# A change to a kernel

A Trainium2 kernel in Tile for eight cores. Each change is traced through the code before it is run; then its result is given, and at the end why.

## The inputs

From the reference program:

~~~python
D_MODEL = 1024
BATCH = 1
SEQ = 512
DEPTH = 1
CHUNK = 64
QBLOCK = 128
A_HEADS = 8
A_HEAD_DIM = 64
A_WIDTH = A_HEADS * A_HEAD_DIM
KV_RANK = 128
IDX_HEADS = 8
IDX_DIM = 64
IDX_TOPK_MAX = 256
IDX_W_SCALE = (IDX_HEADS ** -0.5) * (IDX_DIM ** -0.5)
ATTN_SCALE = A_HEAD_DIM ** -0.5
NUM_BUCKETS = 32
MAX_DISTANCE = 128
B_HEADS = 4
B_KEY_DIM = 128
B_VAL_DIM = 128
B_WIDTH = B_HEADS * B_VAL_DIM
B_FDIM = B_HEADS * B_KEY_DIM
COL_AQ = A_WIDTH
COL_CKV = KV_RANK
COL_IQ = IDX_HEADS * IDX_DIM
COL_IK = IDX_DIM
COL_IW = IDX_HEADS
COL_HQ = B_FDIM
COL_HF = B_FDIM
COL_HI = B_WIDTH
COL_HG = B_WIDTH
IN_WIDTH = COL_AQ + COL_CKV + COL_IQ + COL_IK + COL_IW + COL_HQ + COL_HF + COL_HI + COL_HG
N_EXPERTS = 64
TOP_K = 8
N_GROUPS = 8
TOPK_GROUPS = 4
EXPERT_DIM = 256
SHARED_DIM = 256
ROUTED_SCALE = 2.5
MOE_BLOCK = 512
DEEPNORM_ALPHA = (2 * DEPTH) ** 0.25
DEEPNORM_BETA = (8 * DEPTH) ** -0.25
kernel_name = "hybrid_dsa_hgrn2_moe_deepnorm_adaln"
def setup_float32(seed: int = 0) -> dict:
    key = jax.random.key(0)
    ks = jax.random.split(key, 26)
    L, D = DEPTH, D_MODEL
    nrm = jax.random.normal
    f32 = jnp.float32
    return {
        "x": nrm(ks[0], (BATCH, SEQ, D), f32),
        "c": nrm(ks[1], (BATCH, D), f32),
        "w_ada": nrm(ks[2], (L, D, 6 * D), f32) * (0.1 * D ** -0.5),
        "b_ada": nrm(ks[3], (L, 6 * D), f32) * 0.02,
        "w_in": nrm(ks[4], (L, D, IN_WIDTH), f32) * D ** -0.5,
        "kv_norm_g": 1.0 + 0.02 * nrm(ks[5], (L, KV_RANK), f32),
        "w_uk": nrm(ks[6], (L, A_HEADS, A_HEAD_DIM, KV_RANK), f32) * KV_RANK ** -0.5,
        "w_uv": nrm(ks[7], (L, A_HEADS, KV_RANK, A_HEAD_DIM), f32) * (DEEPNORM_BETA * KV_RANK ** -0.5),
        "rel_bias": nrm(ks[8], (NUM_BUCKETS, A_HEADS), f32) * 0.5,
        "hgrn_lb": nrm(ks[9], (L, B_FDIM), f32),
        "gnorm_g": 1.0 + 0.02 * nrm(ks[10], (L, B_VAL_DIM), f32),
        "w_out": nrm(ks[11], (L, D, D), f32) * (DEEPNORM_BETA * D ** -0.5),
        "ln1_g": 1.0 + 0.02 * nrm(ks[12], (L, D), f32),
        "ln1_b": 0.02 * nrm(ks[13], (L, D), f32),
        "w_router": nrm(ks[14], (L, D, N_EXPERTS), f32) * D ** -0.5,
        "router_bias": 0.01 * nrm(ks[15], (L, N_EXPERTS), f32),
        "w_gate": nrm(ks[16], (L, N_EXPERTS, D, EXPERT_DIM), f32) * D ** -0.5,
        "w_up": nrm(ks[17], (L, N_EXPERTS, D, EXPERT_DIM), f32) * D ** -0.5,
        "w_down": nrm(ks[18], (L, N_EXPERTS, EXPERT_DIM, D), f32) * (DEEPNORM_BETA * EXPERT_DIM ** -0.5),
        "ws_gate": nrm(ks[19], (L, D, SHARED_DIM), f32) * D ** -0.5,
        "ws_up": nrm(ks[20], (L, D, SHARED_DIM), f32) * D ** -0.5,
        "ws_down": nrm(ks[21], (L, SHARED_DIM, D), f32) * (DEEPNORM_BETA * SHARED_DIM ** -0.5),
        "ln2_g": 1.0 + 0.02 * nrm(ks[22], (L, D), f32),
        "ln2_b": 0.02 * nrm(ks[23], (L, D), f32),
    }
def setup_float32(seed=0):
    import zlib
    import numpy as np
    out = dict(_drawn_inputs(seed))
    spreads = {}
    factors = {'kv_norm_g': 5.013, 'gnorm_g': 2.901, 'ln2_g': 2.823, 'ln2_b': 2.909}
    for name, (base, spread) in spreads.items():
        noise = np.random.default_rng([zlib.crc32(name.encode()), seed]).standard_normal(out[name].shape)
        drawn = base * np.exp(spread * noise) if base else spread * noise
        out[name] = __import__('jax').numpy.asarray(drawn.astype(out[name].dtype))
    for name, factor in factors.items():
        out[name] = (out[name] * factor).astype(out[name].dtype)
    return out
def setup_inputs():
    return {k: jnp.asarray(v).astype(jnp.bfloat16) for k, v in setup_float32(0).items()}
~~~

## The kernel

This version passes the check below.

~~~python
import math
import ml_dtypes
import numpy as np
import concourse.bass as bass
from concourse import mybir
BF = mybir.dt.bfloat16
F32 = mybir.dt.float32
HF = mybir.dt.float16
ACT = mybir.ActivationFunctionType
ALU = mybir.AluOpType
AX = mybir.AxisListType
C_AQ, C_CKV, C_IQ, C_IK, C_IW, C_HQ, C_HF, C_HI, C_HG = 0, 512, 640, 1152, 1216, 1224, 1736, 2248, 2760
ALPHA = 2.0 ** 0.25
NEG = -1.0e30
TOPK = 128
N_BISECT = 20
GROUPS = [list(range(8))]
def input_shard_spec():
    eight = ("core_a", "core_b", "hbm")
    return {
        "w_gate": (None, eight, None, None),
        "w_up": (None, eight, None, None),
        "w_down": (None, eight, None, None),
    }
def _t5_bucket(rel):
    nb, max_exact = 16, 8
    ret = np.where(rel > 0, nb, 0)
    n = np.abs(rel)
    nf = np.maximum(n, 1).astype(np.float32)
    large = max_exact + (np.log(nf / np.float32(max_exact)) / np.float32(math.log(128 / max_exact)) * np.float32(nb - max_exact)).astype(np.int32)
    large = np.minimum(large, nb - 1)
    return ret + np.where(n < max_exact, n, large)
def _consts():
    bf = ml_dtypes.bfloat16
    c = {}
    c["eye"] = np.eye(128, dtype=bf)
    c["eyef"] = np.eye(128, dtype=np.float32)
    onehot = np.zeros((32, 1024), np.float32)
    b = _t5_bucket(np.arange(-511, 512))
    onehot[b, np.arange(1023)] = 1.0
    c["onehot"] = onehot.astype(bf)
    m = np.zeros((128, 9, 128), np.float32)
    msk = np.zeros((128, 8, 128), np.float32)
    for l in range(7):
        h = 64 >> l
        for t in range(128):
            mid = (t // (2 * h)) * 2 * h + h
            if t >= mid:
                m[mid : t + 1, l, t] = 1.0
                msk[mid - h : mid, l, t] = 1.0
            else:
                m[t + 1 : mid, l, t] = 1.0
    ar = np.arange(128)
    m[:, 7, :] = ar[:, None] > ar[None, :]
    m[:, 8, :] = ar[:, None] <= ar[None, :]
    msk[:, 7, :] = np.eye(128)
    c["mlev"] = m.astype(bf)
    c["mask"] = msk.astype(bf)
    flip = np.zeros((128, 128), np.float32)
    for hh in range(2):
        for p in range(64):
            flip[hh * 64 + 63 - p, hh * 64 + p] = 1.0
    c["flip"] = flip.astype(bf)
    dup = np.zeros((128, 64), np.float32)
    dup[np.arange(64), np.arange(64)] = 1.0
    dup[64 + np.arange(64), np.arange(64)] = 1.0
    c["dup"] = dup.astype(bf)
    c["dupT"] = np.ascontiguousarray(dup.T).astype(bf)
    adm = np.full((8, 512), -2.0, np.float32)
    flg = np.zeros((8, 1), np.float32)
    for r in range(8):
        adm[r, 64 * (r + 1) :] = NEG
        flg[r, 0] = 1.0 if r >= 4 else 0.0
    c["adm"] = adm
    c["flag"] = flg
    return c
def kernel(tc, ins, outs):
    nc = tc.nc
    pe, dve, act, pool, sp = nc.tensor, nc.vector, nc.scalar, nc.gpsimd, nc.sync
    out = outs[0]
    consts = {k: nc.inline_tensor(v, name="k_" + k) for k, v in _consts().items()}
    def cap(name):
        return consts[name].ap() if hasattr(consts[name], "ap") and callable(consts[name].ap) else consts[name][:]
    w_in = ins["w_in"]
    pid = sp.partition_id()
    pid_v = dve.partition_id()
    g_dram = nc.dram_tensor("g_dram", [8, 1024], BF)
    from contextlib import ExitStack
    es = ExitStack()
    wp = es.enter_context(tc.sbuf_pool(name="wp", bufs=1))
    ps = es.enter_context(tc.psum_pool(name="ps", bufs=8))
    def P(shape=(128, 512), dt=F32):
        return ps.tile(list(shape), dt, name="ps", tag="ps")
    es2 = ExitStack()
    sb = es2.enter_context(tc.sbuf_pool(name="sb", bufs=1))
    def T(name, shape, dt=BF, pl=None, tag=None):
        return (pl or sb).tile(list(shape), dt, name=name, tag=tag or name)
    def exchange(dst, src, pat, kind="repeat", **kw):
        red = kind == "reduce"
        with tc.collective(replica_groups=GROUPS, shared_outs=[dst], shared_ins=[src] if red else [], sems=1) as cc:
            inc = cc.remote_dma_broadcast_einops(dst, src, remote_sem=cc.sems[0], **{kind: pat}, **kw)
            cc.wait_inc(cc.sems[0], inc, acquire=[dst], acquire_for_writing=[src] if red else [])
    def after(dma, dep):
        tc.add_manual_dep(dma.ins, dep.ins.name, mybir.DependencyInfo(mybir.DependencyClass.Sync, mybir.DependencyReason.DATA), reason="load order")
    c8 = T("c8", [8, 128])
    sp.dma_start(out=c8[:], in_=ins["c"][0, :].rearrange("(k p) -> k p", p=128))
    eye = T("eye", [128, 128], pl=wp)
    sp.dma_start(out=eye[:], in_=cap("eye"))
    wada = T("wada", [128, 8, 1024], tag="w16o")
    wada_r = ins["w_ada"][0].rearrange("(k p) n -> p k n", p=128)
    sp.dma_start(out=wada[:, :, 0:256], in_=wada_r[:, :, bass.ds(pid * 256, 256)])
    xo = T("xo", [64, 1024])
    sp.dma_start(out=xo[:], in_=ins["x"][0, bass.ds(pid * 64, 64), :])
    b48 = T("b48", [48, 128])
    sp.dma_start(out=b48[:], in_=ins["b_ada"][0, :].rearrange("(k p) -> k p", p=128))
    win_r = w_in[0].rearrange("(k p) n -> p k n", p=128)
    wik = T("wik", [128, 8, 72])
    sp.dma_start(out=wik[:], in_=win_r[:, :, C_IK : C_IK + 72])
    wckv = T("wckv", [128, 8, 128])
    sp.dma_start(out=wckv[:], in_=win_r[:, :, C_CKV : C_CKV + 128])
    wiqt = T("wiq", [128, 8, 512], tag="w8i")
    wiq = wiqt[:]
    wh = T("wh", [128, 8, 512])
    whf = wh[:, :, 0:256]
    whq = wh[:, :, 256:512]
    xt = T("xt", [128, 4, 1024], tag="x8")
    eyeh = T("eyeh", [128, 128], HF, pl=wp)
    ones64 = T("ones64", [64, 128], HF, pl=wp)
    pool.memset(ones64[:], 1.0)
    pool.tensor_copy(eyeh[:], eye[:])
    ce = T("ce", [8, 128], F32)
    act.activation(ce[:], c8[:], ACT.Tanh, scale=0.5)
    dve.tensor_scalar(ce[:], ce[:], 0.5, 0.5, op0=ALU.mult, op1=ALU.add)
    dve.tensor_tensor(ce[:], ce[:], c8[:], ALU.mult)
    cs = T("cs", [8, 2, 128], HF)
    dve.tensor_copy(cs[:, 0], ce[:])
    dve.tensor_tensor(cs[:, 1], ce[:], cs[:, 0], ALU.subtract)
    pt = P([128, 2, 8], HF)
    for i in range(2):
        pe.transpose(pt[:, i, :], cs[:, i, :], eyeh[0:8, 0:8])
    cT = T("cT", [128, 8, 2], HF)
    dve.tensor_copy(cT[:], pt[:].rearrange("p a b -> p b a"))
    def modpart(c0, n, nm, hold):
        pm = P([128, n, 2])
        for i in range(n):
            for k in range(8):
                pe.matmul(pm[:, i, :], wada[:, k, c0 + i * 128 : c0 + (i + 1) * 128], cT[:, k, :], start=k == 0, stop=k == 7)
        mine = T(nm + "m", [128, n], F32)
        trig = dve.tensor_reduce(mine[:], pm[:], axis=AX.X, op=ALU.add)
        every = T(nm + "e", [128, 8, n], F32)
        exchange(every[:], mine[:], "R p f -> S p R f")
        return every, trig
    pt = P([128, 64], BF)
    pe.transpose(pt[:, 0:48], b48[:], eye[0:48, 0:48])
    bT = T("bT", [128, 48], F32)
    act.copy(bT[:], pt[:, 0:48])
    for i in range(1, 6):
        if i != 3:
            dve.tensor_scalar(bT[:, 8 * i : 8 * i + 8], bT[:, 8 * i : 8 * i + 8], 1.0, None, op0=ALU.add)
    px = P([128, 8, 64], BF)
    for k in range(8):
        pe.transpose(px[:, k, :], xo[:, k * 128 : (k + 1) * 128], eye[0:64, 0:64])
    mod1 = T("mod1", [128, 48], F32)
    mA, trig = modpart(0, 2, "mA", None)
    got = dve.tensor_tensor(mod1[:, 0:16], mA[:].rearrange("p r f -> p (r f)"), bT[:, 0:16], ALU.add)
    def load(dst, src):
        after(sp.dma_start(out=dst, in_=src), got)
    mod2 = mod1[:, 16:48]
    load(wiq, win_r[:, :, C_IQ : C_IQ + 512])
    eyef = T("eyef", [128, 128], F32)
    load(eyef[:], cap("eyef"))
    dup = T("dup", [128, 64])
    load(dup[:], cap("dup"))
    adm = T("adm", [64, 512], F32)
    load(adm[:], cap("adm")[bass.ds(pid, 1), :].to_broadcast([64, 512]))
    flag = T("flag", [128, 1], F32)
    load(flag[:], cap("flag")[bass.ds(pid, 1), :].to_broadcast([128, 1]))
    kvg = T("kvg", [128, 128])
    load(kvg[:], ins["kv_norm_g"][:, :].to_broadcast([128, 128]))
    relb = T("relb", [32, 8])
    load(relb[:], ins["rel_bias"][:, :])
    onehot = T("onehot", [32, 1024])
    load(onehot[:], cap("onehot"))
    mhalf = T("mhalf", [128, 8], F32, pl=wp)
    pool.memset(mhalf[:], -0.5)
    pw = P()
    for k in range(9):
        pe.matmul(pw[:], eye[:], wada[:, 0:2, 0:256], start=True, stop=True)
    uHL = T("uHL", [128, 8, 2, 64], HF)
    uO, uOl = uHL[:, :, 0, :], uHL[:, :, 1, :]
    uOf = T("uOf", [128, 8, 64], F32, tag="h2")
    dve.tensor_tensor(uOf[:], px[:], mod1[:, 8:16].unsqueeze(2).to_broadcast([128, 8, 64]), ALU.mult)
    dve.tensor_tensor(uOf[:], uOf[:], mod1[:, 0:8].unsqueeze(2).to_broadcast([128, 8, 64]), ALU.add)
    act.copy(uO, uOf[:])
    dve.tensor_tensor(uOl, uOf[:], uO, ALU.subtract)
    wkd = T("wkd", [128, 8, 2, 64], tag="n2")
    for j in range(2):
        pool.tensor_copy(wkd[:, :, j, :], wik[:, :, 0:64])
    pik = P([128, 2, 64])
    for k in range(8):
        pe.matmul(pik[:].rearrange("p a b -> p (a b)"), wkd[:, k].rearrange("p a b -> p (a b)"), uHL[:, k].rearrange("p a b -> p (a b)"), start=k == 0, stop=k == 7)
    iko = T("iko", [128, 64], F32)
    act.copy(iko[:], pik[:, 0, :])
    dve.tensor_tensor(iko[:], pik[:, 1, :], iko[:], ALU.add)
    ikhl = T("ikhl", [128, 2, 64], HF)
    act.copy(ikhl[:, 0], iko[:])
    dve.tensor_tensor(ikhl[:, 1], iko[:], ikhl[:, 0], ALU.subtract)
    ikT = T("ikT", [128, 8, 2, 64], HF)
    exchange(ikT[:].rearrange("p r a f -> p r (a f)"), ikhl[:].rearrange("p a f -> p (a f)"), "R p f -> S p R f")
    pz = P([64, 128])
    for k in range(8):
        pe.matmul(pz[:], uO[:, k, :], wckv[:, k, :], start=k == 0, stop=k == 7)
    sqj = T("sqj", [64, 128], F32)
    rs = T("rs", [64, 1], F32)
    act.activation(sqj[:], pz[:], ACT.Square, accum_out=rs[:])
    dve.tensor_scalar(rs[:], rs[:], 1.0 / 128, 1e-6, op0=ALU.mult, op1=ALU.add)
    pool.tensor_tensor(rs[:], rs[:], mhalf[0:64, 0:1], op=ALU.pow)
    cno = T("cno", [64, 128], HF)
    dve.scalar_tensor_tensor(cno[:], pz[:], rs[:], kvg[0:64, :], op0=ALU.mult, op1=ALU.mult)
    pt = P([128, 64], HF)
    pe.transpose(pt[:], cno[:], eyeh[0:64, 0:64])
    cTo = T("cTo", [128, 64], HF)
    act.copy(cTo[:], pt[:])
    cT_ = T("cTk", [128, 512], HF)
    exchange(cT_[:].rearrange("p (r f) -> p r f", r=8), cTo[:], "R p f -> S p R f")
    piw = P()
    for hh in range(2):
        for i, uu in enumerate((uO, uOl)):
            for k in range(8):
                pe.matmul(piw[64 * hh : 64 * hh + 64, 0:4], uu[:, k, :], wik[:, k, 64 + hh : 72 : 2], start=i == 0 and k == 0, stop=i == 1 and k == 7)
    iw = T("iw", [128, 4], F32)
    dve.tensor_copy(iw[:], piw[:, 0:4])
    iqT = T("iqT", [128, 4, 2, 2, 64], HF)
    pool.memset(iqT[:], 0.0)
    iqf = T("iqf", [128, 4, 64], F32)
    pq = P([128, 4, 2, 64])
    for j in range(4):
        for k in range(8):
            pe.matmul(pq[:, j].rearrange("p a b -> p (a b)"), wiq[:, k, j * 128 : (j + 1) * 128], uHL[:, k].rearrange("p a b -> p (a b)"), start=k == 0, stop=k == 7)
    iqc = act.copy(iqf[:], pq[:, :, 1, :])
    gsb = T("gsb", [8, 1024])
    for j in range(2):
        pb = P([8, 512])
        pe.matmul(pb[:], relb[:], onehot[:, j * 512 : (j + 1) * 512], start=True, stop=True)
        act.copy(gsb[:, j * 512 : (j + 1) * 512], pb[:])
    sp.dma_start(out=g_dram[:, :], in_=gsb[:])
    bias = T("bias", [128, 4, 512], tag="b4")
    gview = g_dram[:, :]
    for hh in range(2):
        src = bass.AP(gview.tensor, (7 - pid) * 64 + hh * 1024, [[1, 64], [2048, 4], [1, 512]])
        sp.dma_start(out=bias[64 * hh : 64 * hh + 64], in_=src)
    got = iqc
    xr = ins["x"][0].rearrange("(t p) d -> p t d", p=128)
    load(xt[:, 0:2], xr[:, 0:2])
    load(xt[:, 2:4], ins["x"][0, bass.ds((pid // 4) * 256, 256), :].rearrange("(t p) d -> p t d", p=128))
    hd = pid % 4
    for j, col in enumerate((C_HF, C_HI, C_HQ, C_HG)):
        load(wh[:, :, j * 128 : (j + 1) * 128], win_r[:, :, bass.ds(hd * 128 + col, 128)])
    gng = T("gng", [1, 128])
    load(gng[:], ins["gnorm_g"][:, :])
    mlev = T("mlev", [128, 9, 128])
    load(mlev[:], cap("mlev"))
    lmask = T("lmask", [128, 8, 128])
    load(lmask[:], cap("mask"))
    waq = T("waq", [128, 8, 512], tag="w8i")
    load(waq[:], win_r[:, :, C_AQ : C_AQ + 512])
    wuk = T("wuk", [128, 4, 128])
    load(wuk[:], ins["w_uk"][0].rearrange("(j h) d r -> (h d) j r", h=2))
    load(wada[:, :, 256:768], wada_r[:, :, bass.ds(pid * 512 + 2048, 512)])
    dve.tensor_tensor(iqf[:], pq[:, :, 0, :], iqf[:], ALU.add)
    for hh in range(2):
        o = 64 * hh
        act.copy(iqT[o : o + 64, :, 0, hh, :], iqf[o : o + 64])
        dve.tensor_tensor(iqT[o : o + 64, :, 1, hh, :], iqf[o : o + 64], iqT[o : o + 64, :, 0, hh, :], ALU.subtract)
    def proj_own(wt, nm, us, dt):
        pq = P([128, 4, 64])
        n = len(us) * 8
        for j in range(4):
            for i in range(n):
                pe.matmul(pq[:, j, :], wt[:, i % 8, j * 128 : (j + 1) * 128], us[i // 8][:, i % 8, :], start=i == 0, stop=i == n - 1)
        q = T(nm, [128, 4, 2, 64], dt)
        pool.memset(q[:], 0.0)
        act.copy(q[0:64, :, 0, :], pq[0:64])
        act.copy(q[64:128, :, 1, :], pq[64:128])
        return q
    psc = P([64, 512])
    rl2 = T("rl2", [128, 2, 512], F32, tag="r4")
    dupf = T("dupf", [128, 64], F32)
    dve.tensor_copy(dupf[:], dup[:])
    for j in range(5):
        if j < 4:
            pr = P()
            for n, (a, b) in enumerate(((0, 0), (1, 0), (0, 1))):
                pe.matmul(pr[:], iqT[:, j, a].rearrange("p a b -> p (a b)"), ikT[:, :, b, :], start=n == 0, stop=n == 2)
            dve.tensor_scalar(rl2[:, j % 2, :], pr[:], 0.0, iw[:, j : j + 1], op0=ALU.max, op1=ALU.mult)
        if j > 0:
            pe.matmul(psc[:], dupf[:], rl2[:, (j - 1) % 2, :], start=j == 1, stop=j == 4)
    cn = T("cn", [128, 4, 128], HF)
    pt = P([128, 512], HF)
    for t in range(4):
        pe.transpose(pt[:, t * 128 : (t + 1) * 128], cT_[:, t * 128 : (t + 1) * 128], eyeh[:])
    act.copy(cn[:].rearrange("p a b -> p (a b)"), pt[:])
    mx = T("mx", [64, 2], F32)
    dve.tensor_reduce(mx[:, 0:1], psc[:], axis=AX.X, op=ALU.max)
    dve.tensor_reduce(mx[:, 1:2], psc[:], axis=AX.X, op=ALU.min)
    rng = T("rng", [64, 1], F32)
    dve.tensor_tensor(rng[:], mx[:, 0:1], mx[:, 1:2], ALU.subtract)
    dve.tensor_scalar(rng[:], rng[:], 1e-30, None, op0=ALU.max)
    dve.reciprocal(rng[:], rng[:])
    S = T("S", [64, 512], F32)
    dve.tensor_scalar(S[:], psc[:], mx[:, 1:2], rng[:], op0=ALU.subtract, op1=ALU.mult)
    dve.scalar_tensor_tensor(S[:], S[:], 2.0, adm[:], op0=ALU.add, op1=ALU.add)
    junk = T("junk", [64, 512], HF)
    cnt = T("cnt", [64, 1], F32)
    lo = T("lo", [64, N_BISECT + 3], F32)
    inc = T("inc", [64, N_BISECT + 3], F32)
    dve.memset(lo[:, 0:1], 0.0)
    dve.memset(inc[:, 0:1], 0.5)
    def count(dst, i):
        dve.scalar_tensor_tensor(dst, S[:], lo[:, i : i + 1], inc[:, i : i + 1].to_broadcast([64, 512]), op0=ALU.subtract, op1=ALU.is_ge, accum_out=cnt[:])
    for i in range(N_BISECT):
        w = 2.0 ** -(i + 1)
        count(junk[:], i)
        dve.scalar_tensor_tensor(lo[:, i + 1 : i + 2], lo[:, i : i + 1], -w / 2 if i < N_BISECT - 1 else -w, inc[:, i : i + 1], op0=ALU.add, op1=ALU.add)
        dve.tensor_scalar(inc[:, i + 1 : i + 2], cnt[:], TOPK - 0.5, w, op0=ALU.is_ge, op1=ALU.mult)
    n = N_BISECT
    w = 2.0 ** -n
    dve.tensor_scalar(lo[:, n + 1 : n + 2], lo[:, n : n + 1], w, None, op0=ALU.add)
    dve.tensor_copy(inc[:, n + 1 : n + 2], inc[:, n : n + 1])
    mhi = T("mhi", [64, 512], HF)
    count(mhi[:], n + 1)
    dve.tensor_scalar(cnt[:], cnt[:], -1.0, float(TOPK), op0=ALU.mult, op1=ALU.add)
    pw = P()
    for k in range(8):
        pe.matmul(pw[0:64, :], eyeh[0:64, 0:64], mhi[:], start=True, stop=True)
    tie = T("tie", [64, 512], HF)
    dve.tensor_tensor(lo[:, n + 2 : n + 3], lo[:, n : n + 1], inc[:, n : n + 1], ALU.add)
    dve.scalar_tensor_tensor(tie[:], S[:], lo[:, n + 2 : n + 3], mhi[:], op0=ALU.is_ge, op1=ALU.subtract)
    rank = T("rank", [64, 512], F32)
    zero = T("zero", [64, 512], HF)
    pool.memset(zero[:], 0.0)
    dve.tensor_tensor_scan(rank[:], tie[:], zero[:], 0.0, op0=ALU.add, op1=ALU.add)
    dve.scalar_tensor_tensor(tie[:], rank[:], cnt[:], tie[:], op0=ALU.is_le, op1=ALU.mult)
    dve.tensor_tensor(mhi[:], mhi[:], tie[:], ALU.add)
    nmask = T("nmask", [64, 512])
    dve.tensor_scalar(nmask[:], mhi[:], -1.0, -NEG, op0=ALU.add, op1=ALU.mult)
    uT = T("uT", [128, 8, 512], HF, tag="w8")
    for k in range(8):
        pt = P([128, 512], BF)
        for t in range(4):
            pe.transpose(pt[:, t * 128 : (t + 1) * 128], xt[:, t, k * 128 : (k + 1) * 128], eye[:])
        act.activation(uT[:, k, :], pt[:], ACT.Identity, bias=mod1[:, k : k + 1], scale=mod1[:, 8 + k : 9 + k])
    def hgrn(hook):
        v = T("hv", [128, 4, 128], HF)
        hz = T("hz", [128, 4, 128], F32, tag="h2")
        for t in range(4):
            pz = P([128, 256])
            for k in range(8):
                lhs = uT[:, k, t * 128 : (t + 1) * 128]
                pe.matmul(pz[:], lhs, whf[:, k, :], start=k == 0, stop=k == 7)
            act.copy(v[:, t, :], pz[:, 128:256])
            dve.tensor_copy(hz[:, t, :], pz[:, 0:128])
        got2 = hook()
        hzf = hz[:].rearrange("p a b -> p (a b)")
        e1 = T("e1", [128, 512], F32, tag="f2")
        act.activation(e1[:], hzf, ACT.Abs)
        act.activation(e1[:], e1[:], ACT.Exp, scale=-1.0)
        act.activation(e1[:], e1[:], ACT.Ln, bias=1.0)
        lf = T("lf", [128, 512], F32)
        dve.scalar_tensor_tensor(lf[:], hzf, 0.0, e1[:], op0=ALU.min, op1=ALU.subtract)
        lhi = T("lhi", [128, 4, 128], HF)
        lhif = lhi[:].rearrange("p a b -> p (a b)")
        act.copy(lhif, lf[:])
        llo = T("llo", [128, 4, 128], HF)
        dve.tensor_tensor(llo[:].rearrange("p a b -> p (a b)"), lf[:], lhif, ALU.subtract)
        dve.tensor_tensor(lf[:], lf[:], hzf, ALU.subtract)
        ktm = T("ktm", [128, 4, 128], HF)
        act.activation(ktm[:].rearrange("p a b -> p (a b)"), lf[:], ACT.Exp)
        pt = P([128, 512], HF)
        for t in range(4):
            pe.transpose(pt[:, t * 128 : (t + 1) * 128], ktm[:, t, :], eyeh[:])
        kT = T("kT", [128, 4, 128], HF)
        act.copy(kT[:].rearrange("p a b -> p (a b)"), pt[:])
        pq = P([128, 2, 256])
        for j in range(2):
            for k in range(8):
                pe.matmul(pq[:, j, :], whq[:, k, j * 128 : (j + 1) * 128], uT[:, k, 256:512], start=k == 0, stop=k == 7)
        qe = T("qe", [128, 512], F32, tag="f2")
        pqf = pq[:].rearrange("p a b -> p (a b)")
        act.activation(qe[:], pqf, ACT.Tanh, scale=0.5)
        dve.tensor_scalar(qe[:], qe[:], 0.5, 0.5, op0=ALU.mult, op1=ALU.add)
        qg = T("qg", [128, 2, 2, 128], HF)
        dve.tensor_tensor(qg[:].rearrange("p a b c -> p (a b c)"), pqf, qe[:], ALU.mult)
        E = T("E", [128, 2, 9, 128], HF)
        for b in range(2):
            for s3 in range(3):
                pE = P([128, 3, 128])
                mm = []
                if s3 < 2:
                    mm.append((pE[:], b, mlev[:, 3 * s3 : 3 * s3 + 3, :]))
                else:
                    mm.append((pE[:, 0, :], b, mlev[:, 6, :]))
                    mm.append((pE[:, 1, :], b, mlev[:, 7 if b == 0 else 8, :]))
                    mm.append((pE[:, 2, :], b, mlev[:, 8, :]))
                for i, (o, src, m) in enumerate(mm):
                    last = s3 == 2 and i == 2 and b == 1
                    pe.matmul(o, lhi[:, 2 + src, :], m, start=True, stop=False)
                    pe.matmul(o, llo[:, 2 + src, :], m, start=False, stop=not last)
                    if last:
                        pe.matmul(o, lhi[:, 2, :], ones[:], start=False, stop=False)
                        pe.matmul(o, llo[:, 2, :], ones[:], start=False, stop=True)
                act.activation(E[:, b, 3 * s3 : 3 * s3 + 3, :], pE[:], ACT.Exp)
        pE = P([128, 2, 128])
        for j in range(2):
            ops = [(lhi, j, mlev[:, 7, :]), (llo, j, mlev[:, 7, :])]
            if j == 0:
                ops += [(lhi, 1, ones[:]), (llo, 1, ones[:])]
            for i, (src, t, m) in enumerate(ops):
                pe.matmul(pE[:, j, :], src[:, t, :], m, start=i == 0, stop=i == len(ops) - 1)
        XP = T("XP", [128, 2, 128], HF)
        EP = T("EP", [128, 2, 128], HF)
        act.activation(EP[:], pE[:], ACT.Exp)
        dve.scalar_tensor_tensor(XP[:], EP[:], flag[:], kT[:, 0:2, :], op0=ALU.mult, op1=ALU.mult)
        X = E
        for l in range(7):
            h = 64 >> l
            xv = X[:, :, l, :].rearrange("p b (n two h) -> p two b n h", two=2, h=h)
            kv = kT[:, 2:4, :].rearrange("p b (n two h) -> p two b n h", two=2, h=h)
            qv = qg[:, 0].rearrange("p b (n two h) -> p two b n h", two=2, h=h)
            pool.tensor_tensor(xv[:, 0], xv[:, 0], kv[:, 0], ALU.mult)
            dve.tensor_tensor(xv[:, 1], xv[:, 1], qv[:, 1], ALU.mult)
        dve.tensor_tensor(X[:, 0, 7, :], E[:, 0, 7, :], kT[:, 2, :], ALU.mult)
        dve.tensor_tensor(X[:, 1, 7, :], E[:, 1, 7, :], qg[:, 0, 1, :], ALU.mult)
        for b in range(2):
            dve.tensor_tensor(X[:, b, 8, :], E[:, b, 8, :], qg[:, 0, b, :], ALU.mult)
        A = T("A", [128, 2, 8, 128], HF, tag="a4")
        for b in range(2):
            for hh in range(2):
                pa = P([128, 4, 128])
                for l4 in range(4):
                    l = hh * 4 + l4
                    if l < 7:
                        pe.matmul(pa[:, l4, :], X[:, b, l, :], X[:, b, l, :], start=True, stop=True)
                    else:
                        pe.matmul(pa[:, l4, :], kT[:, 2 + b, :], qg[:, 0, b, :], start=True, stop=True)
                dve.tensor_tensor(A[:, b, hh * 4 : hh * 4 + 4, :], pa[:], lmask[:, hh * 4 : hh * 4 + 4, :], ALU.mult)
        AL = T("AL", [128, 5, 128], HF)
        pa = P([128, 5, 128]) if False else P([128, 4, 128])
        for j in range(2):
            pe.matmul(pa[:, 2 * j : 2 * j + 2, :], XP[:, j, :], X[:, :, 8, :], start=True, stop=True)
        act.copy(AL[:, 0:4, :], pa[:])
        pa = P([128, 128])
        pe.matmul(pa[:], X[:, 0, 7, :], X[:, 1, 7, :], start=True, stop=True)
        act.copy(AL[:, 4, :], pa[:])
        po = P([128, 2, 128])
        pof = po[:].rearrange("p a b -> p (a b)")
        pe.matmul(pof, v[:, 0, :], AL[:, 0:2, :].rearrange("p a b -> p (a b)"), start=True, stop=False)
        pe.matmul(pof, v[:, 1, :], AL[:, 2:4, :].rearrange("p a b -> p (a b)"), start=False, stop=False)
        pe.matmul(po[:, 1, :], v[:, 2, :], AL[:, 4, :], start=False, stop=False)
        for b in range(2):
            for l in range(8):
                pe.matmul(po[:, b, :], v[:, 2 + b, :], A[:, b, l, :], start=False, stop=b == 1 and l == 7)
        o2 = T("o2", [128, 256])
        act.activation(o2[:], pof, ACT.Square)
        pss = P([128, 2])
        for b in range(2):
            pe.matmul(pss[:, b : b + 1], o2[:, b * 128 : (b + 1) * 128], ones[:, 0:1], start=True, stop=True)
        ors2 = T("ors2", [128, 2], F32)
        dve.tensor_scalar(ors2[:], pss[:], 1.0 / 128, 1e-6, op0=ALU.mult, op1=ALU.add)
        pool.tensor_tensor(ors2[:], ors2[:], mhalf[:, 0:2], op=ALU.pow)
        dg = T("dg", [128, 256], HF)
        for b in range(2):
            dve.tensor_scalar(dg[:, b * 128 : (b + 1) * 128], eyeh[:], ors2[:, b : b + 1], None, op0=ALU.mult)
        prs = P([128, 256])
        pe.matmul(prs[:], ones[:], dg[:], start=True, stop=True)
        ors = T("ors", [128, 256], F32)
        act.copy(ors[:], prs[:])
        pgn = P([128, 1])
        pe.matmul(pgn[:], gng[:], onef[:], start=True, stop=True)
        gnc = T("gnc", [128, 1], F32)
        dve.tensor_copy(gnc[:], pgn[:])
        dve.scalar_tensor_tensor(ors[:], pof, gnc[:], ors[:], op0=ALU.mult, op1=ALU.mult)
        ysend = T("ysend", [128, 2, 256], HF)
        dve.tensor_tensor(ysend[:, 0, :], ors[:], qg[:, 1].rearrange("p a b -> p (a b)"), ALU.mult)
        pool.tensor_copy(ysend[:, 1, :], ysend[:, 0, :])
        yrecv = T("yrecv", [128, 8, 64], HF)
        exchange(yrecv[:], ysend[:].rearrange("p a (s f) -> p (a s) f", f=64), "R p S f -> S p R f", kind="rearrange")
        return yrecv, got2
    ones = T("ones", [128, 128], HF)
    dve.memset(ones[:], 1.0)
    onef = T("onef", [1, 1])
    dve.memset(onef[:], 1.0)
    mB = []
    qlat = T("qlat", [128, 8, 64], HF)
    def gates_mod():
        aqT = proj_own(waq, "aqT", (uO,), HF)
        pql = P([128, 8, 64])
        for j in range(4):
            pe.matmul(pql[:, 2 * j : 2 * j + 2, :], wuk[:, j, :], aqT[:, j], start=True, stop=True)
        act.activation(qlat[:], pql[:], ACT.Copy, scale=0.125)
        mB.append(modpart(256, 4, "mB", None)[0])
        got2 = pool.tensor_tensor(mod1[:, 16:48], mB[0][:].rearrange("p r f -> p (r f)"), bT[:, 16:48], ALU.add)
        return got2
    yrecv, got2 = hgrn(gates_mod)
    def load2(dst, src):
        after(sp.dma_start(out=dst, in_=src), got2)
    wuv = T("wuv", [128, 8, 64])
    load2(wuv[:], ins["w_uv"][0].rearrange("h r e -> r h e"))
    dupT = T("dupT", [64, 128])
    load2(dupT[:], cap("dupT"))
    flip = T("flip", [128, 128])
    load2(flip[:], cap("flip"))
    lncol = T("lncol", [16, 128])
    load2(lncol[0:8, :], ins["ln1_g"][0, :].rearrange("(k p) -> k p", p=128))
    load2(lncol[8:16, :], ins["ln1_b"][0, :].rearrange("(k p) -> k p", p=128))
    gT = T("gT", [48, 128], F32)
    pt = P([48, 128])
    pe.transpose(pt[:], mod1[:], eyef[:])
    act.copy(gT[:], pt[:])
    gr_dram = nc.dram_tensor("gr_dram", [48, 128], F32)
    sp.dma_start(out=gr_dram[:, :], in_=gT[:])
    grow = T("grow", [64, 2, 1024], F32, pl=wp)
    for i, row in enumerate((16, 40)):
        sp.dma_start(out=grow[:, i, :], in_=gr_dram[row : row + 8, :].rearrange("a b -> (a b)").unsqueeze(0).to_broadcast([64, 1024]))
    wout = T("wout", [128, 8, 1024], tag="w16o")
    load2(wout[:], ins["w_out"][0].rearrange("(k p) n -> p k n", p=128))
    wrt = T("wrt", [128, 8, 64], pl=wp)
    load2(wrt[:], ins["w_router"][0].rearrange("(k p) n -> p k n", p=128))
    rb = T("rb", [64, 64], pl=wp)
    load2(rb[:], ins["router_bias"][:, :].to_broadcast([64, 64]))
    wsg = T("wsg", [128, 8, 512])
    load2(wsg[:, :, 0:256], ins["ws_gate"][0].rearrange("(k p) n -> p k n", p=128))
    load2(wsg[:, :, 256:512], ins["ws_up"][0].rearrange("(k p) n -> p k n", p=128))
    wsd = T("wsd", [128, 2, 1024], pl=wp)
    load2(wsd[:], ins["ws_down"][0].rearrange("(k p) n -> p k n", p=128))
    lnp = T("lnp", [64, 4, 1024], pl=wp)
    for i, nme in enumerate(("ln1_g", "ln1_b", "ln2_g", "ln2_b")):
        load2(lnp[:, i, :], ins[nme][:, :].to_broadcast([64, 1024]))
    NPRE = 3
    wgA = T("wgA", [128, NPRE, 8, 256], pl=wp)
    wuA = T("wuA", [128, NPRE, 8, 256], pl=wp)
    wgl = [wgA[:, e] for e in range(NPRE)]
    wul = [wuA[:, e] for e in range(NPRE)]
    for e in range(NPRE):
        load2(wgl[e], ins["w_gate"][0, e].rearrange("(k p) n -> p k n", p=128))
        load2(wul[e], ins["w_up"][0, e].rearrange("(k p) n -> p k n", p=128))
    pt = P([128, 16], BF)
    pe.transpose(pt[:], lncol[:], eye[0:16, 0:16])
    lc = T("lc", [128, 16], F32)
    dve.tensor_copy(lc[:], pt[:])
    uA = T("uA", [128, 8], F32)
    uB = T("uB", [128, 8], F32)
    dve.tensor_tensor(uA[:], lc[:, 0:8], mod2[:, 16:24], ALU.mult)
    dve.tensor_tensor(uB[:], lc[:, 8:16], mod2[:, 16:24], ALU.mult)
    dve.tensor_tensor(uB[:], uB[:], mod2[:, 8:16], ALU.add)
    p = T("p", [128, 4, 512], HF, tag="r4")
    nmx = T("nmx", [128, 4], F32)
    sm = T("sm", [128, 4], F32)
    for j in range(4):
        pl = P()
        pe.matmul(pl[:], qlat[:, 2 * j : 2 * j + 2, :], cT_[:], start=True, stop=False)
        pe.matmul(pl[:], flip[:], bias[:, j, :], start=False, stop=False)
        pe.matmul(pl[:], dupT[:], nmask[:], start=False, stop=True)
        dve.tensor_reduce(nmx[:, j : j + 1], pl[:], axis=AX.X, op=ALU.max, negate=True)
        act.activation(p[:, j, :], pl[:], ACT.Exp, bias=nmx[:, j : j + 1], accum_out=sm[:, j : j + 1])
        dve.reciprocal(sm[:, j : j + 1], sm[:, j : j + 1])
        dve.tensor_scalar(p[:, j, :], p[:, j, :], sm[:, j : j + 1], None, op0=ALU.mult)
    pT = T("pT", [128, 4, 512], HF, tag="a4")
    for j in range(4):
        pt = P([128, 4, 128], HF)
        for s in range(4):
            pe.transpose(pt[:, s, :], p[:, j, s * 128 : (s + 1) * 128], eyeh[:])
        (dve.tensor_copy if j % 2 else act.copy)(pT[:, :, j * 128 : (j + 1) * 128], pt[:])
    pol = P()
    for s in range(4):
        pe.matmul(pol[:], cn[:, s, :], pT[:, s, :], start=s == 0, stop=s == 3)
    ol = T("ol", [128, 8, 64], HF)
    act.copy(ol[:].rearrange("p a b -> p (a b)"), pol[:])
    pya = P([128, 4, 64])
    for h in range(8):
        o = 64 * (h % 2)
        pe.matmul(pya[o : o + 64, h // 2, :], wuv[:, h, :], ol[:, h, :], start=True, stop=True)
    yT = T("yT", [128, 8, 64], HF)
    dve.tensor_copy(yT[:, 0:4, :], pya[:])
    dve.tensor_copy(yT[:, 4:8, :], yrecv[:, bass.ds((pid_v // 4) * 4, 4), :])
    def layernorm(z, dst, eps=1e-5):
        st = sb.tile([64, 2, 6], F32, name="lnst", tag="lnst")
        for i in range(2):
            dve.bn_stats(st[:, i, :], z[:, i * 512 : (i + 1) * 512])
        mv = sb.tile([64, 2], F32, name="lnmv", tag="lnmv")
        dve.bn_aggr(mv[:], st[:].rearrange("p a b -> p (a b)"))
        dve.tensor_scalar(mv[:, 1:2], mv[:, 1:2], eps, None, op0=ALU.add)
        pool.tensor_tensor(mv[:, 1:2], mv[:, 1:2], mhalf[0:64, 0:1], op=ALU.pow)
        dve.tensor_scalar(dst, z[:, :], mv[:, 0:1], mv[:, 1:2], op0=ALU.subtract, op1=ALU.mult)
    zz = T("zz", [64, 2, 1024], F32, tag="x8")
    z1 = zz[:, 0, :]
    for i in range(2):
        py = P([64, 512])
        for k in range(8):
            pe.matmul(py[:], yT[:, k, :], wout[:, k, i * 512 : (i + 1) * 512], start=k == 0, stop=k == 7)
        dve.tensor_tensor(z1[:, i * 512 : (i + 1) * 512], py[:], grow[:, 0, i * 512 : (i + 1) * 512], ALU.mult)
        dve.scalar_tensor_tensor(z1[:, i * 512 : (i + 1) * 512], xo[:, i * 512 : (i + 1) * 512], ALPHA, z1[:, i * 512 : (i + 1) * 512], op0=ALU.mult, op1=ALU.add)
    nrm = T("nrm", [64, 1024], F32, pl=wp)
    layernorm(z1, nrm[:])
    nb = T("nb", [64, 1024], HF, tag="n2")
    act.copy(nb[:], nrm[:])
    pt = P([128, 8, 64], HF)
    for k in range(8):
        pe.transpose(pt[:, k, :], nb[:, k * 128 : (k + 1) * 128], eyeh[0:64, 0:64])
    u2 = T("u2", [128, 8, 64], HF, pl=wp)
    u2f = T("u2f", [128, 8, 64], F32, tag="h2")
    dve.tensor_tensor(u2f[:], pt[:], uA[:].unsqueeze(2).to_broadcast([128, 8, 64]), ALU.mult)
    dve.tensor_tensor(u2[:], u2f[:], uB[:].unsqueeze(2).to_broadcast([128, 8, 64]), ALU.add)
    u2a = T("u2a", [128, 8, 8, 64], HF, pl=wp)
    exchange(u2a[:].rearrange("p r k f -> p r (k f)"), u2[:].rearrange("p k f -> p (k f)"), "R p f -> S p R f")
    plg = P([64, 64])
    for k in range(8):
        pe.matmul(plg[:], u2[:, k, :], wrt[:, k, :], start=k == 0, stop=k == 7)
    sc = T("sc", [64, 64], F32)
    act.activation(sc[:], plg[:], ACT.Exp, scale=-1.0)
    dve.tensor_scalar(sc[:], sc[:], 1.0, None, op0=ALU.add)
    dve.reciprocal(sc[:], sc[:])
    sel = T("sel", [64, 8, 8], F32)
    selF = sel[:].rearrange("p a b -> p (a b)")
    dve.tensor_tensor(selF, sc[:], rb[:], ALU.add)
    g8 = T("g8", [64, 8, 8], F32)
    for g in range(8):
        dve.max(g8[:, g, :], sel[:, g, :])
    gs = T("gs", [64, 8], F32)
    dve.tensor_tensor(gs[:], g8[:, :, 0], g8[:, :, 1], ALU.add)
    gt = T("gt", [64, 8], F32)
    dve.max(gt[:], gs[:])
    gm = T("gm", [64, 8], F32)
    dve.tensor_scalar(gm[:], gs[:], gt[:, 3:4], None, op0=ALU.is_ge)
    dve.tensor_scalar(gm[:], gm[:], -1.0, -NEG, op0=ALU.add, op1=ALU.mult)
    dve.tensor_tensor(sel[:], sel[:], gm[:].unsqueeze(2).to_broadcast([64, 8, 8]), ALU.add)
    t8 = T("t8", [64, 8], F32)
    dve.max(t8[:], selF)
    gw = T("gw", [64, 64], F32)
    gsum = T("gsum", [64, 1], F32)
    dve.scalar_tensor_tensor(gw[:], selF, t8[:, 7:8], sc[:], op0=ALU.is_ge, op1=ALU.mult, accum_out=gsum[:])
    dve.reciprocal(gsum[:], gsum[:])
    gts = T("gts", [64, 8, 8], HF)
    dve.tensor_scalar(gts[:].rearrange("p a b -> p (a b)"), gw[:], gsum[:], 2.5, op0=ALU.mult, op1=ALU.mult)
    gall = T("gall", [64, 8, 8], HF, pl=wp)
    exchange(gall[:], gts[:], "R p S f -> S p R f", kind="rearrange")
    psh = P([64, 512])
    for k in range(8):
        pe.matmul(psh[:], u2[:, k, :], wsg[:, k, :], start=k == 0, stop=k == 7)
    she = T("she", [64, 256], F32)
    act.activation(she[:], psh[:, 0:256], ACT.Exp, scale=-1.0)
    dve.tensor_scalar(she[:], she[:], 1.0, None, op0=ALU.add)
    dve.reciprocal(she[:], she[:])
    dve.tensor_tensor(she[:], psh[:, 0:256], she[:], ALU.mult)
    shb = T("shb", [64, 256], HF)
    dve.tensor_tensor(shb[:], psh[:, 256:512], she[:], ALU.mult)
    pt = P([128, 2, 64], HF)
    for k in range(2):
        pe.transpose(pt[:, k, :], shb[:, k * 128 : (k + 1) * 128], eyeh[0:64, 0:64])
    shT = T("shT", [128, 2, 64], HF)
    act.copy(shT[:], pt[:])
    x1a = T("x1a", [64, 1024], F32, pl=wp)
    dve.tensor_tensor(x1a[:], nrm[:], lnp[:, 0, :], ALU.mult)
    dve.tensor_tensor(x1a[:], x1a[:], lnp[:, 1, :], ALU.add)
    ysh = zz[:, 1, :]
    for i in range(2):
        py = P([64, 512])
        for k in range(2):
            pe.matmul(py[:], shT[:, k, :], wsd[:, k, i * 512 : (i + 1) * 512], start=k == 0, stop=k == 1)
        dve.tensor_tensor(ysh[:, i * 512 : (i + 1) * 512], py[:], grow[:, 1, i * 512 : (i + 1) * 512], ALU.mult)
    dve.scalar_tensor_tensor(x1a[:], x1a[:], ALPHA, ysh, op0=ALU.mult, op1=ALU.add)
    es2.close()
    es3 = ExitStack()
    sb = es3.enter_context(tc.sbuf_pool(name="sb3", bufs=1, reuse_waits="tile"))
    wgB = T("wgB", [128, 8 - NPRE, 8, 256], pl=sb)
    wuB = T("wuB", [128, 8 - NPRE, 8, 256], pl=sb)
    wgl += [wgB[:, e] for e in range(8 - NPRE)]
    wul += [wuB[:, e] for e in range(8 - NPRE)]
    for e in range(NPRE, 8):
        sp.dma_start(out=wgl[e], in_=ins["w_gate"][0, e].rearrange("(k p) n -> p k n", p=128))
        sp.dma_start(out=wul[e], in_=ins["w_up"][0, e].rearrange("(k p) n -> p k n", p=128))
    wd = T("wd", [128, 8, 2, 1024], pl=sb)
    for e in range(8):
        sp.dma_start(out=wd[:, e], in_=ins["w_down"][0, e].rearrange("(k p) n -> p k n", p=128))
    gbc = T("gbc", [128, 8, 512], HF, pl=sb)
    for e in range(8):
        gd = sb.tile([64, 4, 8, 16], HF, name="gd", tag="gd", bufs=2)
        gdv = gd[:].rearrange("p t r q -> p r t q")
        for r in range(8):
            pool.tensor_scalar(gdv[:, r], eyeh[0:64, 0:64].rearrange("p (t q) -> p t q", t=4), gall[:, r, e : e + 1], None, op0=ALU.mult)
        pg = P()
        pe.matmul(pg[:], ones64[:], gd[:].rearrange("p t r q -> p (t r q)"), start=True, stop=True)
        act.copy(gbc[:, e, :], pg[:])
    u2v = u2a[:].rearrange("p r k (t q) -> p k t r q", t=4)
    hT = T("hT", [128, 16, 512], HF, pl=sb)
    for e in range(8):
        for f in range(2):
            pg, pu = P(), P()
            for dst, wt in ((pg, wgl), (pu, wul)):
                for k in range(8):
                    pe.matmul(dst[:], wt[e][:, k, f * 128 : (f + 1) * 128], u2v[:, k], start=k == 0, stop=k == 7)
            hs = sb.tile([128, 512], HF, name="hs", tag="hs", bufs=3)
            act.activation(hs[:], pg[:], ACT.Silu)
            hm = sb.tile([128, 512], HF, name="hm", tag="hm", bufs=3)
            dve.tensor_tensor(hm[:], pu[:], hs[:], ALU.mult)
            dve.tensor_tensor(hT[:, 2 * e + f, :], hm[:], gbc[:, e, :], ALU.mult)
    part = T("part", [128, 4, 1024], HF, pl=sb)
    yr = T("yr", [64, 1024], HF, pl=sb)
    for t in range(4):
        for i in range(2):
            py = P()
            for ef in range(16):
                pe.matmul(py[:], hT[:, ef, 128 * t : 128 * t + 128], wd[:, ef // 2, ef % 2, i * 512 : (i + 1) * 512], start=ef == 0, stop=ef == 15)
            (act.copy if i else dve.tensor_copy)(part[:, t, i * 512 : (i + 1) * 512], py[:])
        exchange(yr[16 * t : 16 * t + 16, :], part[:, t, :], "R (S q) n -> S q n", kind="reduce", op=ALU.add)
    z2 = T("z2", [64, 1024], F32, pl=sb)
    dve.tensor_tensor(z2[:], yr[:], grow[:, 1, :], ALU.mult)
    dve.tensor_tensor(z2[:], z2[:], x1a[:], ALU.add)
    n2 = T("n2", [64, 1024], F32, pl=sb)
    layernorm(z2, n2[:])
    dve.tensor_tensor(n2[:], n2[:], lnp[:, 2, :], ALU.mult)
    ob = T("ob", [64, 1024], pl=sb)
    dve.tensor_tensor(ob[:], n2[:], lnp[:, 3, :], ALU.add)
    oall = T("oall", [64, 8, 1024], pl=sb)
    exchange(oall[:], ob[:], "R p n -> S p R n")
    sp.dma_start(out=out[0].rearrange("(r p) n -> p r n", p=64), in_=oall[:])
    es3.close()
    es.close()
~~~

## The check

Each version is built for the chip and then run in the instruction-level simulator with its race detector on. The run must end, and the outputs must be finite and agree with the reference within bounds. A version can fail by a data race, a semaphore race, a deadlock, NaN or inf, wrong values, a read of memory that it has not written, or a refusal by the build. The simulator fills memory that was never written with NaN and refuses most reads of bytes that still belong to an earlier tile. Tile gives a tile its slot at its first write; tiles of one tag take their slots in the order in which the code first writes them, while other ready work may be reordered; a deadlock over slots is found when the kernel is built.

## Change 1, to the kernel above

~~~diff
--- before.py
+++ after.py
@@ -330,9 +330,6 @@
     mhi = T("mhi", [64, 512], HF)
     count(mhi[:], n + 1)
     dve.tensor_scalar(cnt[:], cnt[:], -1.0, float(TOPK), op0=ALU.mult, op1=ALU.add)
-    pw = P()
-    for k in range(8):
-        pe.matmul(pw[0:64, :], eyeh[0:64, 0:64], mhi[:], start=True, stop=True)
     tie = T("tie", [64, 512], HF)
     dve.tensor_tensor(lo[:, n + 2 : n + 3], lo[:, n : n + 1], inc[:, n : n + 1], ALU.add)
     dve.scalar_tensor_tensor(tie[:], S[:], lo[:, n + 2 : n + 3], mhi[:], op0=ALU.is_ge, op1=ALU.subtract)
@@ -350,7 +347,7 @@
         for t in range(4):
             pe.transpose(pt[:, t * 128 : (t + 1) * 128], xt[:, t, k * 128 : (k + 1) * 128], eye[:])
         act.activation(uT[:, k, :], pt[:], ACT.Identity, bias=mod1[:, k : k + 1], scale=mod1[:, 8 + k : 9 + k])
-    def hgrn(hook):
+    def hgrn():
         v = T("hv", [128, 4, 128], HF)
         hz = T("hz", [128, 4, 128], F32, tag="h2")
         for t in range(4):
@@ -360,9 +357,23 @@
                 pe.matmul(pz[:], lhs, whf[:, k, :], start=k == 0, stop=k == 7)
             act.copy(v[:, t, :], pz[:, 128:256])
             dve.tensor_copy(hz[:, t, :], pz[:, 0:128])
-        got2 = hook()
+        pq = P([128, 2, 256])
+        for j in range(2):
+            for k in range(8):
+                pe.matmul(pq[:, j, :], whq[:, k, j * 128 : (j + 1) * 128], uT[:, k, 256:512], start=k == 0, stop=k == 7)
+        yield
+        qe = T("qe", [128, 512], F32, tag="f2")
+        pqf = pq[:].rearrange("p a b -> p (a b)")
+        act.activation(qe[:], pqf, ACT.Tanh, scale=0.5)
+        dve.tensor_scalar(qe[:], qe[:], 0.5, 0.5, op0=ALU.mult, op1=ALU.add)
+        qg = T("qg", [128, 2, 2, 128], HF)
+        dve.tensor_tensor(qg[:].rearrange("p a b c -> p (a b c)"), pqf, qe[:], ALU.mult)
         hzf = hz[:].rearrange("p a b -> p (a b)")
-        e1 = T("e1", [128, 512], F32, tag="f2")
+        ktm = T("ktm", [128, 4, 128], HF)
+        ktmf = ktm[:].rearrange("p a b -> p (a b)")
+        act.activation(ktmf, hzf, ACT.Tanh, scale=0.5)
+        dve.tensor_scalar(ktmf, ktmf, -0.5, 0.5, op0=ALU.mult, op1=ALU.add)
+        e1 = T("e1", [128, 512], F32, tag="f2b")
         act.activation(e1[:], hzf, ACT.Abs)
         act.activation(e1[:], e1[:], ACT.Exp, scale=-1.0)
         act.activation(e1[:], e1[:], ACT.Ln, bias=1.0)
@@ -373,24 +384,6 @@
         act.copy(lhif, lf[:])
         llo = T("llo", [128, 4, 128], HF)
         dve.tensor_tensor(llo[:].rearrange("p a b -> p (a b)"), lf[:], lhif, ALU.subtract)
-        dve.tensor_tensor(lf[:], lf[:], hzf, ALU.subtract)
-        ktm = T("ktm", [128, 4, 128], HF)
-        act.activation(ktm[:].rearrange("p a b -> p (a b)"), lf[:], ACT.Exp)
-        pt = P([128, 512], HF)
-        for t in range(4):
-            pe.transpose(pt[:, t * 128 : (t + 1) * 128], ktm[:, t, :], eyeh[:])
-        kT = T("kT", [128, 4, 128], HF)
-        act.copy(kT[:].rearrange("p a b -> p (a b)"), pt[:])
-        pq = P([128, 2, 256])
-        for j in range(2):
-            for k in range(8):
-                pe.matmul(pq[:, j, :], whq[:, k, j * 128 : (j + 1) * 128], uT[:, k, 256:512], start=k == 0, stop=k == 7)
-        qe = T("qe", [128, 512], F32, tag="f2")
-        pqf = pq[:].rearrange("p a b -> p (a b)")
-        act.activation(qe[:], pqf, ACT.Tanh, scale=0.5)
-        dve.tensor_scalar(qe[:], qe[:], 0.5, 0.5, op0=ALU.mult, op1=ALU.add)
-        qg = T("qg", [128, 2, 2, 128], HF)
-        dve.tensor_tensor(qg[:].rearrange("p a b c -> p (a b c)"), pqf, qe[:], ALU.mult)
         E = T("E", [128, 2, 9, 128], HF)
         for b in range(2):
             for s3 in range(3):
@@ -420,6 +413,11 @@
         XP = T("XP", [128, 2, 128], HF)
         EP = T("EP", [128, 2, 128], HF)
         act.activation(EP[:], pE[:], ACT.Exp)
+        pt = P([128, 512], HF)
+        for t in range(4):
+            pe.transpose(pt[:, t * 128 : (t + 1) * 128], ktm[:, t, :], eyeh[:])
+        kT = T("kT", [128, 4, 128], HF)
+        act.copy(kT[:].rearrange("p a b -> p (a b)"), pt[:])
         dve.scalar_tensor_tensor(XP[:], EP[:], flag[:], kT[:, 0:2, :], op0=ALU.mult, op1=ALU.mult)
         X = E
         for l in range(7):
@@ -433,6 +431,7 @@
         dve.tensor_tensor(X[:, 1, 7, :], E[:, 1, 7, :], qg[:, 0, 1, :], ALU.mult)
         for b in range(2):
             dve.tensor_tensor(X[:, b, 8, :], E[:, b, 8, :], qg[:, 0, b, :], ALU.mult)
+        yield
         A = T("A", [128, 2, 8, 128], HF, tag="a4")
         for b in range(2):
             for hh in range(2):
@@ -460,6 +459,7 @@
         for b in range(2):
             for l in range(8):
                 pe.matmul(po[:, b, :], v[:, 2 + b, :], A[:, b, l, :], start=False, stop=b == 1 and l == 7)
+        yield
         o2 = T("o2", [128, 256])
         act.activation(o2[:], pof, ACT.Square)
         pss = P([128, 2])
@@ -485,23 +485,21 @@
         pool.tensor_copy(ysend[:, 1, :], ysend[:, 0, :])
         yrecv = T("yrecv", [128, 8, 64], HF)
         exchange(yrecv[:], ysend[:].rearrange("p a (s f) -> p (a s) f", f=64), "R p S f -> S p R f", kind="rearrange")
-        return yrecv, got2
+        yield yrecv
     ones = T("ones", [128, 128], HF)
     dve.memset(ones[:], 1.0)
     onef = T("onef", [1, 1])
     dve.memset(onef[:], 1.0)
-    mB = []
+    stage = hgrn()
+    next(stage)
     qlat = T("qlat", [128, 8, 64], HF)
-    def gates_mod():
-        aqT = proj_own(waq, "aqT", (uO,), HF)
-        pql = P([128, 8, 64])
-        for j in range(4):
-            pe.matmul(pql[:, 2 * j : 2 * j + 2, :], wuk[:, j, :], aqT[:, j], start=True, stop=True)
-        act.activation(qlat[:], pql[:], ACT.Copy, scale=0.125)
-        mB.append(modpart(256, 4, "mB", None)[0])
-        got2 = pool.tensor_tensor(mod1[:, 16:48], mB[0][:].rearrange("p r f -> p (r f)"), bT[:, 16:48], ALU.add)
-        return got2
-    yrecv, got2 = hgrn(gates_mod)
+    aqT = proj_own(waq, "aqT", (uO,), HF)
+    pql = P([128, 8, 64])
+    for j in range(4):
+        pe.matmul(pql[:, 2 * j : 2 * j + 2, :], wuk[:, j, :], aqT[:, j], start=True, stop=True)
+    act.activation(qlat[:], pql[:], ACT.Copy, scale=0.125)
+    mB, _ = modpart(256, 4, "mB", None)
+    got2 = pool.tensor_tensor(mod1[:, 16:48], mB[:].rearrange("p r f -> p (r f)"), bT[:, 16:48], ALU.add)
     def load2(dst, src):
         after(sp.dma_start(out=dst, in_=src), got2)
     wuv = T("wuv", [128, 8, 64])
@@ -513,15 +511,6 @@
     lncol = T("lncol", [16, 128])
     load2(lncol[0:8, :], ins["ln1_g"][0, :].rearrange("(k p) -> k p", p=128))
     load2(lncol[8:16, :], ins["ln1_b"][0, :].rearrange("(k p) -> k p", p=128))
-    gT = T("gT", [48, 128], F32)
-    pt = P([48, 128])
-    pe.transpose(pt[:], mod1[:], eyef[:])
-    act.copy(gT[:], pt[:])
-    gr_dram = nc.dram_tensor("gr_dram", [48, 128], F32)
-    sp.dma_start(out=gr_dram[:, :], in_=gT[:])
-    grow = T("grow", [64, 2, 1024], F32, pl=wp)
-    for i, row in enumerate((16, 40)):
-        sp.dma_start(out=grow[:, i, :], in_=gr_dram[row : row + 8, :].rearrange("a b -> (a b)").unsqueeze(0).to_broadcast([64, 1024]))
     wout = T("wout", [128, 8, 1024], tag="w16o")
     load2(wout[:], ins["w_out"][0].rearrange("(k p) n -> p k n", p=128))
     wrt = T("wrt", [128, 8, 64], pl=wp)
@@ -544,15 +533,16 @@
     for e in range(NPRE):
         load2(wgl[e], ins["w_gate"][0, e].rearrange("(k p) n -> p k n", p=128))
         load2(wul[e], ins["w_up"][0, e].rearrange("(k p) n -> p k n", p=128))
-    pt = P([128, 16], BF)
-    pe.transpose(pt[:], lncol[:], eye[0:16, 0:16])
-    lc = T("lc", [128, 16], F32)
-    dve.tensor_copy(lc[:], pt[:])
-    uA = T("uA", [128, 8], F32)
-    uB = T("uB", [128, 8], F32)
-    dve.tensor_tensor(uA[:], lc[:, 0:8], mod2[:, 16:24], ALU.mult)
-    dve.tensor_tensor(uB[:], lc[:, 8:16], mod2[:, 16:24], ALU.mult)
-    dve.tensor_tensor(uB[:], uB[:], mod2[:, 8:16], ALU.add)
+    next(stage)
+    gT = T("gT", [48, 128], F32)
+    pt = P([48, 128])
+    pe.transpose(pt[:], mod1[:], eyef[:])
+    act.copy(gT[:], pt[:])
+    gr_dram = nc.dram_tensor("gr_dram", [48, 128], F32)
+    sp.dma_start(out=gr_dram[:, :], in_=gT[:])
+    grow = T("grow", [64, 2, 1024], F32, pl=wp)
+    for i, row in enumerate((16, 40)):
+        sp.dma_start(out=grow[:, i, :], in_=gr_dram[row : row + 8, :].rearrange("a b -> (a b)").unsqueeze(0).to_broadcast([64, 1024]))
     p = T("p", [128, 4, 512], HF, tag="r4")
     nmx = T("nmx", [128, 4], F32)
     sm = T("sm", [128, 4], F32)
@@ -565,7 +555,8 @@
         act.activation(p[:, j, :], pl[:], ACT.Exp, bias=nmx[:, j : j + 1], accum_out=sm[:, j : j + 1])
         dve.reciprocal(sm[:, j : j + 1], sm[:, j : j + 1])
         dve.tensor_scalar(p[:, j, :], p[:, j, :], sm[:, j : j + 1], None, op0=ALU.mult)
-    pT = T("pT", [128, 4, 512], HF, tag="a4")
+    next(stage)
+    pT = T("pT", [128, 4, 512], HF, tag="a4b")
     for j in range(4):
         pt = P([128, 4, 128], HF)
         for s in range(4):
@@ -580,6 +571,16 @@
     for h in range(8):
         o = 64 * (h % 2)
         pe.matmul(pya[o : o + 64, h // 2, :], wuv[:, h, :], ol[:, h, :], start=True, stop=True)
+    yrecv = next(stage)
+    pt = P([128, 16], BF)
+    pe.transpose(pt[:], lncol[:], eye[0:16, 0:16])
+    lc = T("lc", [128, 16], F32)
+    dve.tensor_copy(lc[:], pt[:])
+    uA = T("uA", [128, 8], F32)
+    uB = T("uB", [128, 8], F32)
+    dve.tensor_tensor(uA[:], lc[:, 0:8], mod2[:, 16:24], ALU.mult)
+    dve.tensor_tensor(uB[:], lc[:, 8:16], mod2[:, 16:24], ALU.mult)
+    dve.tensor_tensor(uB[:], uB[:], mod2[:, 8:16], ALU.add)
     yT = T("yT", [128, 8, 64], HF)
     dve.tensor_copy(yT[:, 0:4, :], pya[:])
     dve.tensor_copy(yT[:, 4:8, :], yrecv[:, bass.ds((pid_v // 4) * 4, 4), :])
~~~

### Trace

1. Hunks in order.
   - (a) `mhi` warm-up: deletes `pw` and eight matmuls, one "ps" slot fewer.
   - (b) `hgrn(hook)` becomes a generator, `hgrn()`.
   - (c) The `pq` projection (16 matmuls) moves up, then the first `yield`. `qe`/`qg` move before the log-sigmoid. `ktm` is now 0.5 - 0.5*tanh(z/2). `e1` moves from tag "f2" to "f2b".
   - (d) The old `ktm`, `kT`, `pq`, `qe`, `qg` lines are deleted from their place.
   - (e) `kT` transposes move after `EP`.
   - (f) Yields before `A`, after `po`, and `yield yrecv`.
   - (g) The hook body is inlined after `next(stage)`; `mB` is a tile, no longer a list.
   - (h) The `gT`/`gr_dram`/`grow` block moves after the loads and after the second `next`.
   - (i) `pT` moves from tag "a4" to "a4b".
   - (j) The `lc`/`uA`/`uB` block moves after `yrecv = next(stage)`.

2. Hunk (a). The removed `pw` was only written, by `pe.matmul(pw[0:64, :], ...)`, and no line reads it. `mhi` is still written by `count(mhi[:], n + 1)` and read by `tie`. Nothing is lost.

3. Generator protocol, hunks (b), (f), (g). There are four yields and four `next(stage)` calls. The first stops after `pq`, the second before `A`, the third after `po`, and the fourth returns `yrecv`. Names used inside exist in time: `ones` and `onef` are memset before `stage = hgrn()`, while `mlev`, `lmask`, `flag` and `gng` are loaded earlier. `modpart` returns `every, trig`, so `mB, _ = modpart(...)` gives a tile and `mB[:]` is valid. `got2` is set before `load2` is first called. This closes.

4. PSUM slots: can tiles held over a yield use up the eight? `pq` (2*256*4 = 2048 bytes, one bank) is held over `proj_own`'s `pq`, `pql` and `pm`. That is four live at most, and each later tile has its own reader (`act.copy(q[0:64...`, `qlat`, `tensor_reduce`). `po` is held over four `pt`, `pol` and `pya`; those drain into `pT`, `ol` and, later, `yT`. In the last stage `po` and `pya` are live while `pss`, `prs` and `pgn` come and go. No drain of an early tile needs a later tile's slot beyond eight. There is no cycle here.

5. Shared SBUF tags. "h2" goes `uOf`, `hz`, `u2f`: the last reads of `hz` are `Abs` and the `lf` line, both in the second stage, before `u2f`. "r4" goes `rl2`, then `p`: the score matmuls read `rl2` far earlier. "w16o" goes `wada`, then `wout`: `modpart(256, 4, ...)` is the last reader of `wada` and stands before the load. "x8" goes `xt`, `zz`, unchanged. "f2" and "a4" now hold one tile each. No slot waits for a later tile.

6. New `ktm` values. sigmoid(-z) = 0.5 - 0.5*tanh(z/2), so the formula is right. `ktm` is fp16: tanh near 1 is rounded in steps of about 2^-11, so the absolute error of `ktm` stays around 2^-12 or slightly more. Previously exp gave small relative error. For z = 4, k is 0.018, so the error is about 1 to 2 percent of a small key. The large keys keep about three digits. Finite, and no sign of a gross error. `lf` is no longer overwritten by `lf - hzf`; its readers `lhif` and `llo` want log f, and get it. ScalarE and VectorE both act on SBUF here, which is legal.

7. `kT` placement, hunk (e). `act.copy(kT[:]...)` now stands after `EP` and before `XP`, the first reader. `xv` times `kv` and `X[:, 0, 7, :]` come later still. `qg` is written before all its readers. Closed.

8. Hunk (h). `gT` transposes `mod1[:]`, whose columns 16:48 are written by `got2` before. `gr_dram` is written and then read by two DMAs on SP, in the same code relation as before. The loads placed ahead wait on `got2` or on `wada`, neither of which needs `grow`. The first reader of `grow` is `z1`. Closed. Hunk (j): `lncol` is loaded before, and `uA` and `uB` are first read at `u2f`. Closed.

9. SBUF space. Two tags are new: "f2b" [128,512] F32 = 2048 bytes, and "a4b" 4*512*2 = 4096 bytes, so 6144 more per partition. Does that still fit while `wp` and `sb` are both open? Each tag is one slot, padded to 32 bytes.
   - `wp`: three 256-byte tiles plus `mhalf` 32 = 800; `grow` 8192, `wrt` 1024, `rb` 128, `wsd` 4096, `lnp` 8192, `wgA`+`wuA` 24576, `nrm` 4096, `u2` 1024, `u2a` 8192, `gall` 128, `x1a` 4096. Total 64544.
   - `sb`, from `c8` to `wh`: 256+16384+2048+256+1152+2048+8192+8192 = 38528. "x8" 8192 gives 46720.
   - `ce` through `onehot`: 6592, giving 53312. `uHL`, "h2", "n2": 59456. `iko` through `cTk`: 63968. `iw` through `gsb`: 69120. "b4" through `wuk`: 78848.
   - "r4" 4096, `dupf` 256, `cn` 1024: 84224. `mx` through `nmask`: 93728. `uT` 8192: 101920.
   - `hv`, old "f2", `lf`, `lhi`, `llo`, `ktm`, `kT`, `qg`, `E`, `XP`, `EP`: 117792. "a4" 4096, `AL` 1280, then `o2` through `yrecv`: 127328.
   - `ones` through `mBe`: 129824. `wuv` through `gT`: 132128. `wsg` 8192: 140320. `lc` through `yT`: 142560. Layernorm and router tiles: 143968. `she`, `shb`, `shT`: 145760.

10. Before the change: 64544 + 145760 = 210304 bytes. The Trainium skill's SBUF page gives 224 KiB active less 16 KiB of descriptor scratch, about 208 KiB = 212992 bytes. The old kernel fits with 2688 bytes to spare. After: 210304 + 6144 = 216448, which is 3456 bytes over. No SBUF tile was removed to pay for it; only a PSUM `pw` went. `NPRE = 3` agrees with that limit: a fourth expert would add 8192 and not fit.

11. Could a close of `sb` help? `es2.close()` stands after `x1a`, so both new tags and all of `wp` share the space until then. The later pool `sb3` is irrelevant to the excess. The limit is stated as approximate, which leaves some doubt, but the excess is over 3 KiB.

12. Weighing. Ordering, names, PSUM slots and values close. The space sum does not: two tags that used to share slots with `qe` and `A` now have their own, with 2.6 KiB available for 6 KiB. This would be met at build time, ahead of any run. The forecast is a build refusal for lack of SBUF.

Verdict before the run: the build refuses it (chance of passing: 27 in 100).

### Result

The version was refused by the build.

~~~text
ValueError: Not enough space for pool "sb" with 148.34375 kb per partition, max_allocated=0 in MemoryType.SB. There was 144.8125 kb per partition left
Pool allocated at kernel.py:114
~~~

## Trying a fix

Steps 9 and 10 found this. Pool "sb" wants 148.34375 kb, their 151904 bytes; 144.8125 kb is 148288, so 3616 must go. Tag "f2b" holds 2048, "a4b" 4096: only "a4b" suffices alone. `A` is last read before `pT` is first written, so `pT` can return to "a4".

~~~diff
--- before.py
+++ after.py
@@ -557,5 +557,5 @@
         dve.tensor_scalar(p[:, j, :], p[:, j, :], sm[:, j : j + 1], None, op0=ALU.mult)
     next(stage)
-    pT = T("pT", [128, 4, 512], HF, tag="a4b")
+    pT = T("pT", [128, 4, 512], HF, tag="a4")
     for j in range(4):
         pt = P([128, 4, 128], HF)
~~~

The pool falls to 147808 bytes, 480 under the 148288 left. The copies into `pT` now wait for the `po` matmuls that read `A`; those stand before the third yield and need nothing from `pT`, so no cycle arises. What remains is what the refusal hid: PSUM slots while `po` and `pya` stay live, and the coarser fp16 `ktm`. Both look bearable. Chance of passing: 87 in 100.

The patched version passed the check.

The run confirms that one 4,096-byte slot was enough and that the check found no second fault behind the refusal; the patched version was not run on a chip. The patch cures the fault for the check. It gives up the separate slot of `pT`, so its copies wait for the `po` matmuls that read `A`. Tag "x8", whose `xt` is last read by the `uT` transposes and which also has room, was another place, untested.

## Why change 1 failed

The rule is the pool's sum: with `bufs=1`, tiles of one tag share a slot as large as the largest of them, and each new tag adds its full size while "wp" stays open on the same partitions. Before the change `e1` shared "f2" with `qe`, and `pT` shared "a4" with `A`. That left 2,528 bytes to spare. The removed `pw` is PSUM and pays for nothing in SBUF.

On a chip. The build refuses this version, so no program exists and nothing reaches a chip.

The trace in hindsight. The forecast of the trace was right, and steps 9 and 10 decided it.

Step 10 is false in "2688 bytes to spare" and "3456 bytes over": the message leaves 148,288 for "sb", so 2,528 and 3,616. The difference of 160 bytes lies in the assumed 212,992 limit against a "wp" of 64,544; no printed line accounts for it. Step 12's "2.6 KiB available" is 2.47.

Step 6 is false in "around 2^-12 or slightly more" and in "about 1 to 2 percent": fp16 tanh just below 1 rounds by at most 2^-12, halved to 2^-13, so about 0.68 percent of 0.018. The patched version keeps this `ktm` form and passed the check.

Step 11's doubt about the limit is settled: the build refuses. Step 1's "one "ps" slot fewer" is one PSUM tile fewer: the pool keeps its `bufs=8` slots.

To carry over. With `bufs=1`, when a change gives a tile its own tag instead of one it shared with a tile at least as large, add the tile's full per-partition bytes to the pool's total and compare with what the other open pools leave; a tag whose last reader is already past, whose slot is large enough, and whose next tile is first written only after the last read of the moved tile, can take the tile instead at no cost in space.
